# A change to a kernel

A Trainium2 kernel in raw Bass. Each change is traced through the code before it is run; then its result is given, and at the end why.

## The inputs

From the reference program:

~~~python
D_MODEL = 2048
BATCH = 1
SEQ = 512
DEPTH = 1
DEC_BATCH = 8
DEC_SEQ = 4
PAST_LEN = 4096
PAGE_SIZE = 128
HEAD = 128
D_MIX = D_MODEL
D_A = D_MIX // 4
D_B = D_MIX // 4
D_C = D_MIX - D_A - D_B
H_A = D_A // HEAD
DQ_A = HEAD // 2
DV_A = HEAD
H_B = D_B // HEAD
DH_B = HEAD
CMP_BLOCK = 64
N_SEL = 16
WINDOW = 512
H_C = D_C // HEAD
DQK_C = HEAD // 2
DV_C = HEAD
CONV_W = 4
MLSTM_CHUNK = 64
Q_BLOCK = 128
EPS = 1e-6
IN_WIDTHS = (
    H_A * 2 * DQ_A, H_A * 2 * DQ_A, D_A, D_A,
    D_B, 6 * DH_B, 3 * H_B, D_B,
    2 * H_C * DQK_C, D_C, 2 * H_C, D_C, D_C,
)
N_IN = sum(IN_WIDTHS)
kernel_name = 'hybrid_diffattn_nsa_mlstm_step'
_drawn_inputs = setup_inputs
def setup_inputs(seed: int = 0) -> dict:
    key = jax.random.key(seed)
    ks = jax.random.split(key, 32)
    n_pages = PAST_LEN // PAGE_SIZE
    used = DEC_BATCH * n_pages
    n_pool = used + max(1, used // 4)
    win_buf = min(WINDOW, PAST_LEN)
    nrm = jax.random.normal
    inp = {}
    inp['x_prompt'] = nrm(ks[0], (BATCH, SEQ, D_MODEL), jnp.float32)
    inp['x_sample'] = nrm(ks[1], (DEC_BATCH, DEC_SEQ, D_MODEL), jnp.float32)
    inp['cache_a_kv'] = nrm(ks[2], (DEPTH, n_pool, PAGE_SIZE, 2, H_A, HEAD), jnp.float32)
    inp['cache_b_kv'] = nrm(ks[3], (DEPTH, n_pool, PAGE_SIZE, 4, DH_B), jnp.float32)
    inp['state_b_win'] = nrm(ks[4], (DEPTH, DEC_BATCH, win_buf, 2, DH_B), jnp.float32)
    inp['state_c_conv'] = nrm(ks[5], (DEPTH, DEC_BATCH, CONV_W - 1, 2 * H_C * DQK_C), jnp.float32)
    inp['state_c_C'] = 0.1 * nrm(ks[6], (DEPTH, DEC_BATCH, H_C, DV_C, DQK_C), jnp.float32)
    inp['state_c_n'] = 0.1 * nrm(ks[7], (DEPTH, DEC_BATCH, H_C, DQK_C), jnp.float32)
    inp['state_c_m'] = nrm(ks[8], (DEPTH, DEC_BATCH, H_C), jnp.float32)
    perm = jax.random.permutation(ks[9], n_pool)
    inp['page_table'] = perm[:used].reshape(DEC_BATCH, n_pages).astype(jnp.int32)
    inp['norm_g'] = 1.0 + 0.02 * nrm(ks[10], (DEPTH, D_MODEL), jnp.float32)
    inp['w_in'] = nrm(ks[11], (DEPTH, D_MODEL, N_IN), jnp.float32) * D_MODEL ** -0.5
    inp['w_out'] = nrm(ks[12], (DEPTH, D_MIX, D_MODEL), jnp.float32) * D_MIX ** -0.5
    inp['a_qk_g'] = 1.0 + 0.02 * nrm(ks[13], (DEPTH, 2, DQ_A), jnp.float32)
    inp['a_lambda'] = 0.1 * nrm(ks[14], (DEPTH, 4, DQ_A), jnp.float32)
    inp['a_out_g'] = 1.0 + 0.02 * nrm(ks[15], (DEPTH, DV_A), jnp.float32)
    inp['b_qk_g'] = 1.0 + 0.02 * nrm(ks[16], (DEPTH, 4, DH_B), jnp.float32)
    inp['b_cmp_w'] = (1.0 + 0.1 * nrm(ks[17], (DEPTH, 2, CMP_BLOCK), jnp.float32)) / CMP_BLOCK
    inp['c_conv_w'] = nrm(ks[18], (DEPTH, CONV_W, 2 * H_C * DQK_C), jnp.float32) * CONV_W ** -0.5
    inp['c_conv_b'] = 0.02 * nrm(ks[19], (DEPTH, 2 * H_C * DQK_C), jnp.float32)
    gate_noise = 0.1 * nrm(ks[20], (DEPTH, 2, H_C), jnp.float32)
    inp['c_gate_b'] = gate_noise + jnp.array([0.0, 3.0], jnp.float32)[None, :, None]
    inp['c_out_g'] = 1.0 + 0.02 * nrm(ks[21], (DEPTH, DV_C), jnp.float32)
    return inp
def setup_inputs(seed=0):
    import zlib
    import numpy as np
    out = dict(_drawn_inputs(seed))
    spreads = {}
    factors = {'cache_b_kv': 6.674,
     'a_qk_g': 3.63,
     'a_out_g': 8.0,
     'b_qk_g': 4.117,
     'b_cmp_w': 8.0,
     'c_out_g': 8.0}
    for name, (base, spread) in spreads.items():
        noise = np.random.default_rng([zlib.crc32(name.encode()), seed]).standard_normal(out[name].shape)
        drawn = base * np.exp(spread * noise) if base else spread * noise
        out[name] = __import__('jax').numpy.asarray(drawn.astype(out[name].dtype))
    for name, factor in factors.items():
        out[name] = (out[name] * factor).astype(out[name].dtype)
    return out
~~~

## The kernel

This version passes the check below. Parts that the changes do not touch are left out, as marked.

~~~python
from contextlib import ExitStack
import concourse.bass as bass
from concourse import mybir
F32 = mybir.dt.float32
I32 = mybir.dt.int32
F32R = mybir.dt.float32r
ACT = mybir.ActivationFunctionType
ALU = mybir.AluOpType
AX_X = mybir.AxisListType.X
P = 128
D = 2048
KC = D // P
SEQ = 512
DB, DT = 8, 4
NS = DB * DT
ROWS = SEQ + NS
PT = SEQ // P
TILES = [(P * t, P) for t in range(PT)] + [(SEQ, NS)]
N_IN = 7964
# ... lines 20 to 27 left out
WIN = 512
# ... lines 29 to 33 left out
RING, EARLY = 4, 2
# ... lines 35 to 40 left out
C_AZ, C_Z = 4892, [6428, 7452]
T_AQ, T_AK, T_AV, T_BQ, T_KC = 0, 512, 1024, 1536, 2048
T_VC, T_KS, T_VS, T_KW, T_VW = 2176, 2304, 2432, 2560, 2688
TW = 2816
# ... lines 45 to 51 stand in the diff
    + [T_BQ + HEAD * h for h in range(HB)] + [T_KS, T_KW]
class Stage:
    def __init__(self, nc, name, side=None):
        self.nc, self.name, self.stack, self.used = nc, name, ExitStack(), []
# ... lines 56 to 68 left out
    def sem(self, name):
        self.used.append(self.nc.alloc_semaphore(f"{self.name}_{name}"))
        return self.used[-1]
    def sems(self, name, n):
        return [self.sem(f"{name}{i}") for i in range(n)]
class Chain:
    def __init__(self, eng, sem):
        self.eng, self.sem, self.n = eng, sem, 0
# ... lines 77 to 80 left out
class Projection:
    PC, RING, NP = 2, 4, KC // 2
# ... lines 83 to 85 left out
    def __init__(self, nc, d, k, s):
        self.nc, self.d, self.k = nc, d, k
        PC, RING = self.PC, self.RING
# ... lines 89 to 94 left out
        self.xhi = s.sb("xhi", [P, KC, SEQ], F32R)
        self.xlo = s.sb("xlo", [P, KC, SEQ], F32R)
        self.xs = s.sb("xs", [P, KC, NS])
        self.ps = [s.ps(f"ps{i}", [P, SLAB]) for i in range(8)]
        self.w_loaded = s.sems("w_loaded", RING)
# ... lines 100 to 104 left out
        self.pages_loaded = s.sems("pages_loaded", 3)
        self.pages_used = s.sem("pages_used")
        self.pooled_out = s.sem("pooled_out")
        self.product_ready = s.sems("product_ready", 3)
        self.evacuated = s.sems("evacuated", 5)
        self.stored = s.sems("stored", 5)
# ... lines 111 to 125 left out
        return sum(n for _, n in SLABS[j])
# ... lines 127 to 138 left out
        _, ids = self.nc.values_load_multi_w_load_instructions(
            self.table[0:1, 4 * q:4 * q + 4], engines=[mybir.EngineType.SP],
            min_val=0, max_val=self.d.cache_b.shape[0] - 1)
# ... lines 142 to 144 left out
    def store(self, sp, j):
        n, at = self.width(j), sum(self.width(x) for x in range(j))
        for t, (r0, rows) in enumerate(TILES[:PT]):
            sp.wait_ge(self.evacuated[t], j + 1)
            sp.dma_start(self.d.proj[r0:r0 + rows, at:at + n], self.out[:, t, 0:n]).then_inc(self.stored[t], 16)
        sp.wait_ge(self.evacuated[4], j + 1)
        for i in range(4):
            sp.dma_start(self.d.proj[SEQ:ROWS, at + n // 4 * i:at + n // 4 * (i + 1)],
                         self.out4[NS * i:NS * i + NS, 0:n // 4]).then_inc(self.stored[4], 16)
# ... lines 154 to 166 left out
    def sp_end(self, sp):
        self.store(sp, len(SLABS) - 1)
        for t in range(5):
            sp.wait_ge(self.stored[t], (16 if t < PT else 64) * self.stores(len(SLABS)))
# ... lines 171 to 184 left out
    def act_slot(self, act, g):
# ... lines 186 to 196 left out
        if j >= AZ:
            for t in range(5):
# ... lines 199 to 202 left out
                else:
                    self.wait_product(act, j, t)
                    act.wait_ge(self.stored[t], (16 if t < PT else 64) * self.stores(j))
# ... lines 206 to 208 left out
        for t in (1, 3):
# ... lines 210 to 213 left out
            if j:
                act.wait_ge(self.stored[t], 16 * j)
# ... lines 216 to 222 left out
    def dve_slot(self, dve, g):
# ... lines 224 to 244 left out
        for t in (0, 2):
            dve.wait_ge(self.product_ready[t], j + 1)
            if j:
                dve.wait_ge(self.stored[t], 16 * j)
# ... lines 249 to 251 left out
        if j:
            dve.wait_ge(self.stored[4], 64 * j)
# ... lines 254 to 325 left out
class Norms:
    BEGIN = 51
    AQ, AK, BQ, KS, KW, W = 0, 512, 1024, 1536, 1664, 1792
    def __init__(self, nc, d, k, host, x, sq, s):
        self.d, self.k, self.host, self.sq = d, k, host, sq
        flat = x[:].rearrange("p t n -> p (t n)")
        self.rows = [flat[:, self.W * t:self.W * t + self.W] for t in range(5)]
# ... lines 333 to 341 left out
        self.tile_loaded = s.sems("n_tile_loaded", 5)
# ... lines 343 to 353 left out
        self.stored = s.sems("n_stored", 5)
    def heads(self, t):
        rows = TILES[t][1]
# ... lines 357 to 361 left out
    def places(self, t):
        (r0, rows), T = TILES[t], self.rows[t]
        proj = self.d.proj[r0:r0 + rows, :]
# ... lines 365 to 367 left out
    def load(self, pool, t):
        pool.wait_ge(self.host.stored[t], (16 if t < PT else 64) * 6)
        for there, here in self.places(t):
            pool.dma_start(here, there).then_inc(self.tile_loaded[t], 16)
    def store(self, pool, t):
        pool.wait_ge(self.normed, t + 1)
        for there, here in self.places(t):
            pool.dma_start(there, here).then_inc(self.stored[t], 16)
# ... lines 376 to 380 left out
    def pool(self, pool):
# ... lines 382 to 384 left out
        for t, (_, rows) in enumerate(TILES):
# ... lines 386 to 393 left out
        for t in range(5):
            pool.wait_ge(self.stored[t], 48)
# ... lines 396 to 402 left out
        rows = TILES[t][1]
# ... lines 404 to 412 left out
        for v, _, _ in self.heads(t):
# ... lines 414 to 449 left out
def project(nc, d, k, a, end):
    with Stage(nc, "px") as s:
# ... lines 452 to 461 left out
        x_loaded = [s.sems(f"x_loaded{t}", n) for t, n in enumerate(PIECES)]
# ... lines 463 to 476 left out
        def load_x(eng, t, piece):
            r0, rows = TILES[t]
            n = D // PIECES[t]
            eng.dma_start(x[:, t, n * piece:n * piece + n],
                          d.x_prompt[r0:r0 + rows, n * piece:n * piece + n]).then_inc(x_loaded[t][piece], 16)
# ... lines 482 to 613 left out
class SampleBlocks:
    def __init__(self, nc, d, k, s, bank, kept):
# ... lines 616 to 651 left out
        self.stored = s.sem("d_stored")
    def pool_begin(self, pool):
# ... lines 654 to 657 left out
        for h in range(1 - HB, HB):
            pool.affine_select(out=self.same[:], in_=self.same[:], compare_op=ALU.not_equal, fill=1.0,
                               base=DT * h, pattern=[[-1, P]], channel_multiplier=1).then_inc(self.masks_ready, 1)
# ... lines 661 to 668 left out
    def pool_end(self, pool):
        pool.wait_ge(self.out, 1)
        for h in range(HB):
            c = 1536 + HEAD * h
            pool.dma_start(self.d.o_att[SEQ:ROWS, c:c + HEAD], self.o_s[NS * h:NS * h + NS, :]).then_inc(self.stored, 16)
        pool.wait_ge(self.stored, 16 * HB)
    def pe_begin(self, pe):
        pe.wait_ge(self.normed, 1)
        for b in range(DB):
            last = pe.transpose(self.bank[:, NBLK * b:NBLK * b + NBLK], self.kc[:, b, :], self.k.ident[0:NBLK, 0:NBLK])
        last.then_inc(self.turned, 1)
# ... lines 680 to 726 left out
        for _ in range(7):
# ... lines 728 to 745 left out
    def dve(self, dve, row_copied, sample_turns):
        k, bank, st, step = self.k, self.bank, self.st, self.step
        rows = lambda x0, n: k.attS[:, x0:x0 + n, :]
# ... lines 749 to 773 left out
        dve.tensor_copy(self.pdT[:, :, :].rearrange("p h (b x) -> p h b x", x=36)[:, :, :, 0:DT],
# ... lines 775 to 789 left out
        for i in range(4):
            part = slice(32 * i, 32 * i + 16)
            dve.tensor_copy(k.selb[part, :, :, :], bank[part, :].rearrange(
# ... lines 793 to 799 stand in the diff
        self.kc = s.sb("p_kc", [32, HEAD])
        self.sq = s.sb("p_sq", [32, HEAD])
        self.ss = s.sb("p_ss", [32, 3])
# ... lines 803 to 823 left out
    def pe(self, pe, all_turned):
        k, cx, cy = self.k, self.cx, self.cy
        for _ in range(self.BEGIN):
            yield
        pe.wait_ge(*all_turned)
        for p in range(PT):
            for a in range(2):
                c = row_col(T_KC) + HEAD * a
# ... lines 832 to 834 left out
        for _ in range(5):
# ... lines 836 to 847 left out
    def act(self, act):
        k, cx = self.k, self.cx
        for _ in range(self.BEGIN):
# ... lines 851 to 858 left out
        for _ in range(7):
# ... lines 860 to 863 left out
    def dve(self, dve, gain):
        k, cx, cy, st = self.k, self.cx, self.cy, self.st
        step = Chain(dve, self.dve_step)
        for _ in range(self.BEGIN):
# ... lines 868 to 904 left out
def load_group(nc, d, k, sp, m, a, b, wait=None):
    _, pages = nc.values_load_multi_w_load_instructions(
        k.page_rows[0:1, 4 * m:4 * m + 4], engines=[mybir.EngineType.SP],
        min_val=0, max_val=d.cache_b.shape[0] - 1)
    if wait is not None:
        sp.wait_ge(*wait)
    for i in range(4):
        sp.dma_start(a[:, i, :], d.cache_a[bass.ds(pages[i], 1), :, :]
                     .rearrange("a p n -> p (a n)")).then_inc(k.a_loaded[m % RING], 16)
    for i in range(4):
        sp.dma_start(b[:, i, :], d.cache_b[bass.ds(pages[i], 1), :, 256:512]
                     .rearrange("a p n -> p (a n)")).then_inc(k.b_loaded[m % RING], 16)
# ... lines 917 to 950 left out
def prompt_units(tiles):
    units = []
    for t in tiles:
# ... lines 954 to 958 left out
    for u, (t, sec, _, _, p0, vcol) in enumerate(units):
# ... lines 960 to 963 left out
    return units, pvs
def prompt_attend(nc, d, k, out):
    units, pvs = prompt_units(range(EARLY_T))
# ... lines 967 to 973 stand in the diff
    with Stage(nc, "pa") as s:
        e = s.sb("e", [P, 6, WIDE])
        w = s.sb("w", [P, 2, WIDE])
        wT = s.sb("wT", [P, 2, EARLY_T, P])
        causal = s.sb("causal", [P, P])
        nm = s.sb("nm", [P, NU])
        l = s.sb("l", [P, NU])
        r = s.sb("r", [P, NU])
# ... lines 982 to 989 left out
        of_samples = SampleBlocks(nc, d, k, s, s.ps("blocks", [P, 512]), out.kept)
        of_prompt = PromptBlocks(nc, d, k, s, row_banks)
        made = s.sem("made")
        v_loaded = s.sems("v_loaded", 5)
        v_copied = s.sem("v_copied")
        rows_loaded = s.sems("rows_loaded", 10)
# ... lines 996 to 1003 left out
        scaled = s.sem("scaled")
        turned = s.sem("turned")
        copied = s.sem("copied")
# ... lines 1007 to 1013 stand in the diff
        NA = [sum(1 for v in pvs[:i] if v[2] == 0) for i in range(NPV + 1)]
        def maps(i):
            return (pvs[i][0] - 1, pvs[i][0]) if pvs[i][2] == 0 else (pvs[i][0],)
        def tile(t):
            return k.rows_p[:, t, :] if t < PT else k.rows_s[:, :]
        def a_values(t):
            return k.vals[:, t, 0:AV] if t < PT else k.vals_s[:, 0:AV]
        with nc.Block() as block:
            @block.sync
            def _(sp):
                for t in TURNS:
                    r0, rows = TILES[t]
                    for x, (c0, c1) in enumerate(((0, T_AV), (T_BQ, TW))):
                        sp.dma_start(tile(t)[0:rows, row_col(c0):row_col(c0) + c1 - c0],
# ... lines 1028 to 1058 stand in the diff
                pool.memset(causal[:], 0.0).then_inc(made, 1)
                pool.wait_ge(made, 1)
                pool.affine_select(out=causal[:], in_=causal[:], compare_op=ALU.is_ge, fill=NEG,
                                   base=0, pattern=[[-1, P]], channel_multiplier=1).then_inc(made, 1)
# ... lines 1063 to 1065 left out
                of_samples.pool_begin(pool)
                of_prompt.pool(pool)
                for t in TURNS:
                    rows = TILES[t][1]
                    pool.wait_ge(rows_loaded[2 * t + 1], 16)
                    v = k.vals[:, t, AV:] if t < PT else k.vals_s[:, AV:]
                    for x, c in enumerate((T_VS, T_VW)):
                        pool.tensor_copy(v[:, HEAD * x:HEAD * x + HEAD],
                                         tile(t)[0:rows, row_col(c):row_col(c) + HEAD]).then_inc(v_copied, 1)
                decode_masks(pool, k, c_zeroed, c_made)
                out.pool_gates(pool)
                of_samples.pool_end(pool)
            @block.tensor
            def _(pe):
                def turn_rows(t):
                    rows = TILES[t][1]
                    for q in range(NQ):
                        if q % 2 == 0:
                            pe.wait_ge(rows_loaded[2 * t + q // 2], 16)
                        n = NQ * TURNS.index(t) + q
                        if n >= 2:
                            pe.wait_ge(row_copied, n - 1)
                        for c in range(4 * q, min(4 * q + 4, XCH)):
                            last = pe.transpose(row_banks[n % 2][:, (c % 4) * P:(c % 4) * P + rows],
                                                tile(t)[0:rows, row_col(X_COL[c]):row_col(X_COL[c]) + P], k.ident[0:rows, 0:rows])
                        last.then_inc(row_turned, 1)
                def score(i):
# ... lines 1093 to 1095 left out
                    if pair[0] % 16 == 0:
                        pe.wait_ge(row_copied, NQ * (TURNS.index(t) + 1))
# ... lines 1098 to 1119 left out
                def attend(i):
# ... lines 1121 to 1124 left out
                    if sec == 0 and h == 0:
                        pe.wait_ge(v_loaded[t], 16)
                    if sec == 1 and h == 0:
                        pe.wait_ge(v_copied, 2 * TURNS.index(t) + 2)
                    pe.wait_ge(copied, i + 1)
                    for b in range(t + 1):
                        last = pe.matmul(po[c % 2][:, h, :], wT[:, i % 2, b, :],
# ... lines 1132 to 1143 stand in the diff
                    if 2 <= i < NPV + 2:
                        attend(i - 2)
                    if i + 1 < NPV:
                        score(i + 1)
                    for guest in guests:
                        next(guest, None)
                for guest in guests:
                    for _ in guest:
                        pass
            @block.scalar
            def _(act):
# ... lines 1155 to 1163 left out
                def copy_rows(t):
                    r0, rows = TILES[t]
                    for q in range(NQ):
                        n, m = NQ * TURNS.index(t) + q, min(4, XCH - 4 * q)
# ... lines 1168 to 1171 left out
                guests = (of_samples.act(act), of_prompt.act(act))
                of_samples.act_begin(act)
                for i in range(NPV + 3):
                    for t in TURN_AT.get(i, ()):
# ... lines 1176 to 1182 left out
                    for guest in guests:
                        next(guest, None)
                for guest in guests:
                    for _ in guest:
                        pass
            @block.vector
            def _(dve):
# ... lines 1190 to 1194 left out
                def weigh(i):
# ... lines 1196 to 1201 left out
                    if i >= 2 and a >= 2:
                        j = next(x for x in range(NPV) if NA[x] == a - 2 and pvs[x][2] == 0)
# ... lines 1204 to 1218 left out
                def finish(i):
# ... lines 1220 to 1222 left out
                    if c >= 2:
                        dve.wait_ge(stored[c % 2], 16 * (c // 2))
# ... lines 1225 to 1233 left out
                guests = (of_samples.dve(dve, row_copied, NQ), of_prompt.dve(dve, gain))
                of_samples.dve_begin(dve, gain, gain_loaded)
                for u in maps(0):
                    row_max(u)
                for i in range(NPV + 3):
# ... lines 1239 to 1247 left out
                    for guest in guests:
                        next(guest, None)
                for guest in guests:
                    for _ in guest:
# ... lines 1252 to 1257 stand in the diff
        self.NU, self.NSEC = len(self.units), PT + 3 * (PT - EARLY_T)
        self.jobs = [("blocks", t) for t in range(PT)] + [("head", i) for i in range(len(self.pvs))]
        self.job_of = {t: t for t in range(PT)}
        self.job_of.update({PT + v[0]: PT + i for i, v in enumerate(self.pvs)})
        self.scores, self.tp, self.po = banks
        self.e = s.sb("g_e", [P, 2, SEQ])
        self.w = s.sb("g_w", [P, SEQ])
# ... lines 1265 to 1267 left out
        self.nm = s.sb("g_nm", [P, self.NU])
        self.l = s.sb("g_l", [P, self.NU])
        self.r = s.sb("g_r", [P, self.NU])
# ... lines 1271 to 1279 left out
        self.stored = s.sem("g_stored")
    def a_before(self, u):
        return sum(1 for v in self.pvs if v[2] == 0 and v[0] < u)
    def steps(self):
        end = PT + self.NU
# ... lines 1285 to 1291 left out
    def section(self, j):
# ... lines 1293 to 1295 left out
        _, t, sec, h, _ = self.pvs[i]
        return PT + 3 * (t - EARLY_T) + sec, t, sec, h == 3
# ... lines 1298 to 1347 left out
        for s_, t_, v_, _, _ in self.steps():
# ... lines 1349 to 1379 left out
        for s_, t_, _, _, _ in self.steps():
# ... lines 1381 to 1385 left out
    def dve(self, dve):
# ... lines 1387 to 1392 left out
        def weigh(i):
# ... lines 1394 to 1398 left out
            if a:
                dve.wait_ge(self.turned, next(self.turned_of(v[0]) for v in self.pvs
# ... lines 1401 to 1405 left out
        def finish(j):
            c, t, sec, _ = self.section(j)
            dve.wait_ge(self.summed, j + 1)
            if c:
                dve.wait_ge(self.stored, 16 * c)
# ... lines 1411 to 1419 left out
        for s_, _, _, w_, f_ in self.steps():
# ... lines 1421 to 1427 left out
    def pool(self, pool):
        for _, _, _, _, f_ in self.steps():
            yield
            if f_ is not None and self.section(f_)[3]:
                c, t, sec, _ = self.section(f_)
                pool.wait_ge(self.finished, c + 1)
                pool.dma_start(self.d.o_att[P * t:P * t + P, 512 * sec:512 * sec + 512], self.o[:]).then_inc(self.stored, 16)
        pool.wait_ge(self.stored, 16 * self.NSEC)
def decode_attend(nc, d, k, out):
# ... lines 1437 to 1441 left out
    N = len(steps)
# ... lines 1443 to 1446 left out
    turns = [(n, j) for n in range(N) for j in jobs[n]]
    first_turn = [sum(len(x) for x in jobs[:n]) for n in range(N + 1)]
    act_turns = [sum(1 for m, j in turns if m < n and j % 2 == 0) for n in range(N + 1)]
    dve_turns = [sum(1 for m, j in turns if m < n and j % 2 == 1) for n in range(N + 1)]
    a_steps = [n for n in range(N) if steps[n][1] != "win"]
    a_of = {n: a for a, n in enumerate(a_steps)}
    tp_order = []
    for n in range(N + 2):
        own = [("key", n, x) for x in range(len(jobs[n]))] if n < N else []
# ... lines 1456 to 1459 left out
    tp_at = {job: i for i, job in enumerate(tp_order)}
    with Stage(nc, "da") as s:
        pa_ = s.sb("pa", [P, RING - EARLY, 4, 1024])
        pb_ = s.sb("pb", [P, RING - EARLY, 4, 256])
        pa = [k.early_a[r] if r < EARLY else pa_[:, r - EARLY, :, :] for r in range(RING)]
        pb = [k.early_b[r] if r < EARLY else pb_[:, r - EARLY, :, :] for r in range(RING)]
# ... lines 1466 to 1488 left out
        guest = LateTiles(nc, d, k, s, (gs, gt, go))
# ... lines 1490 to 1515 left out
        at = {(b, what, p): n for n, (b, what, p) in enumerate(steps)}
        def a_col(what, p):
            return p if what == "page" else NG
        with nc.Block() as block:
            @block.sync
            def _(sp):
                for n, (b, what, p) in enumerate(steps):
                    if what == "page":
                        m = b * NG + p
                        if m < EARLY:
                            continue
                        old = next((x + 1 for x in range(N) if steps[x][1] == "page"
                                    and steps[x][0] * NG + steps[x][2] == m - RING), None)
                        load_group(nc, d, k, sp, m, pa[m % RING], pb[m % RING], (summed, old) if old else None)
                    elif what == "win":
                        if b:
                            sp.wait_ge(summed, n - G + 1)
                        sp.dma_start(pw[:], d.b_win[b, :, :].rearrange("(i p) n -> p i n", p=P)).then_inc(win_loaded, 16)
                sp.wait_ge(summed, at[DB - 1, "win", 0] + 1)
# ... lines 1535 to 1540 stand in the diff
                for g in range(2):
                    out.load_w(sp, g)
            @block.gpsimd
            def _(pool):
                for _ in guest.pool(pool):
# ... lines 1546 to 1549 left out
            def _(pe):
# ... lines 1551 to 1604 left out
                def turn_p(n):
# ... lines 1606 to 1617 left out
                    pe.wait_ge(biased, min(n + 2, N))
# ... lines 1619 to 1657 left out
                tiles = guest.pe(pe)
                for n in range(N + 2):
                    if n == 1:
                        pe.wait_ge(consts_ready, 1)
                    if 1 <= n <= N:
                        score(n - 1)
# ... lines 1664 to 1679 stand in the diff
                    pass
                for x, (c0, c1) in enumerate(((S0, W0), (W0, NC))):
                    for c in range(c0, c1):
                        pe.wait_ge(last_weighed, c - S0 + 1)
# ... lines 1684 to 1686 left out
            def _(act):
                def copy_turn(n, x):
                    if n >= N or x >= len(jobs[n]) or jobs[n][x] % 2:
# ... lines 1690 to 1742 left out
                def weigh_last():
                    i = (DB - 1) % 2
                    act.wait_ge(weighed, DB)
                    act.wait_ge(o_copied, N)
# ... lines 1747 to 1751 left out
                tiles = guest.act(act)
                for n in range(N + 9):
                    if 3 <= n < N + 3:
                        copy_o(n - 3)
                    if n == N + 1:
                        out.square_c(act, 0, 3, 6, sa)
# ... lines 1758 to 1763 stand in the diff
                    copy_turn(n, 4)
                    if n == N:
                        act.wait_ge(exped_a, len(a_steps))
                        out.square_c(act, 0, 0, 3, sa)
                    if n == N + 1:
                        out.square_c(act, 0, 6, HC, sa)
                        out.square_a(act, 0, 0, 1, sa)
                    if n >= G + 3 and (n - 3) % G == 0 and (n - 3) // G <= DB:
                        b = (n - 3) // G - 1
                        act.wait_ge(centred, b + 1)
# ... lines 1774 to 1780 stand in the diff
                out.square_a(act, 0, 1, HA, sa)
                out.root(act, 0)
                act.wait_ge(last_summed, 1)
                act.activation(os_[:, :, DB - 1, :], go[:, 0:2, :], ACT.Copy)
            @block.vector
            def _(dve):
                step = Chain(dve, dve_step)
                def copy_turn(n, x):
                    if n >= N or x >= len(jobs[n]) or jobs[n][x] % 2 == 0:
# ... lines 1790 to 1891 left out
                out.dve_gains(dve)
                tiles = guest.dve(dve)
                for n in range(N + 10):
# ... lines 1895 to 1907 stand in the diff
def hosted(nc, host, first, last, guest):
    def beats(part, g):
        for _ in range(4 if g % host.NP < host.NP - 1 else 0):
            next(part, None)
    with nc.Block() as block:
        @block.sync
        def _(sp):
            part = guest.sp(sp)
            for g in range(first, last):
                host.sp_slot(sp, g)
# ... lines 1918 to 1920 left out
            if last == host.SLOTS:
                host.sp_end(sp)
        @block.gpsimd
        def _(pool):
            for _ in guest.pool(pool):
                pass
        @block.scalar
        def _(act):
            part = guest.act(act)
            for g in range(first, last):
                host.act_slot(act, g)
# ... lines 1932 to 1935 left out
        def _(dve):
            part = guest.dve(dve)
            for g in range(first, last):
                host.dve_slot(dve, g)
# ... lines 1940 to 1943 left out
        def _(pe):
            part = guest.pe(pe)
            for g in range(first, last):
                host.pe_slot(pe, g, part)
            for _ in part:
                pass
class Convolve:
    JOBS = [("w", 0, h) for h in range(2)] + [("old", 0, h) for h in range(2)] \
        + [("x", t, h) for t in range(5) for h in range(2)]
    N = len(JOBS)
    def __init__(self, nc, d, k, host, s):
        self.d, self.k, self.host = d, k, host
        self.banks = host.ps[5:8]
# ... lines 1957 to 1960 left out
        self.xp = s.sb("xp", [P, 8, SEQ + 3])
        self.xs = s.sb("xs", [P, 8, DB, DT + 3])
        self.sig = s.sb("sig", [P, 2, ROWS])
        self.gin = s.sb("gin", [P, 5, 2 * HC])
        self.gbias = s.sb("gbias", [HC, 2])
        self.t0 = s.sb("t0", [HC, ROWS])
        self.t1 = s.sb("t1", [HC, ROWS])
        self.x_loaded = s.sems("x_loaded", 3)
# ... lines 1969 to 1978 left out
        self.f_exped = s.sem("f_exped")
        self.f_logged = s.sem("f_logged")
        self.k_turned = s.sem("k_turned")
# ... lines 1982 to 1987 stand in the diff
        d, CQ = self.d, C_CQK
        def load_x(t):
            r0, rows = TILES[t]
            if t >= 3:
                sp.wait_ge(self.turned, 4 + 2 * (t - 2))
            sp.dma_start(self.x[0:rows, t % 3, :], d.proj[r0:r0 + rows, CQ:CQ + QKC]).then_inc(self.x_loaded[t % 3], 16)
# ... lines 1994 to 1998 left out
        for t, (r0, rows) in enumerate(TILES):
            sp.wait_ge(self.host.stored[t], (16 if t < PT else 64) * 6)
            sp.dma_start(self.gin[0:rows, t, :], d.proj[r0:r0 + rows, C_CIF:C_CIF + 2 * HC]).then_inc(self.g_loaded, 16)
        for _ in range(12):
            yield
        for t in range(5):
            sp.wait_ge(self.host.stored[t], (16 if t < PT else 64) * 8)
# ... lines 2006 to 2008 left out
        sp.dma_start(d.conv_p, d.proj[SEQ - 3:SEQ, CQ:CQ + QKC]).then_inc(self.stored, 16)
        for b in range(DB):
            r = SEQ + DT * b
            sp.dma_start(d.conv_s[b], d.proj[r + 1:r + DT, CQ:CQ + QKC]).then_inc(self.stored, 16)
        for _ in range(self.START - 12 + 2):
# ... lines 2014 to 2017 left out
            yield
        sp.wait_ge(self.stored, 16 * (DB + 1))
    EARLY, START, TAPS = 3, 24, 24
# ... lines 2021 to 2026 stand in the diff
        for n, (what, t, h) in enumerate(self.JOBS):
            for _ in range(self.pause(n)):
                yield
# ... lines 2030 to 2034 left out
            else:
                pe.wait_ge(self.x_loaded[t % 3], 16 * (t // 3 + 1))
                src, rows = self.x[:, t % 3, :], TILES[t][1]
# ... lines 2038 to 2047 left out
        for a in range(2):
            pe.wait_ge(self.copied, self.N - 1 + a)
# ... lines 2050 to 2058 left out
        for _ in range(self.TAPS + 4 + 2):
            yield
        for t, (r0, rows) in enumerate(TILES):
# ... lines 2062 to 2066 left out
            for c in range(4):
                last = pe.transpose(self.tp(t)[0:rows, c, :], k.qkT[:, 4 + c, r0:r0 + rows], k.ident[:])
            last.then_inc(self.k_turned, 1)
            yield
    def act(self, act):
        k = self.k
        for _ in range(self.START + self.N - 4 + 3):
# ... lines 2074 to 2078 left out
        for _ in range(self.TAPS):
# ... lines 2080 to 2086 left out
    def dve(self, dve):
# ... lines 2088 to 2090 left out
        for n, (what, t, h) in enumerate(self.JOBS):
# ... lines 2092 to 2101 left out
            else:
                ins = dve.tensor_copy(self.xs[:, c, :, 3:3 + DT], tp[:, :, 0:NS].rearrange("p c (b t) -> p c b t", b=DB))
# ... lines 2104 to 2106 left out
        for a in range(2):
            dve.wait_ge(self.g_turned, a + 1)
            dve.tensor_scalar(gates[a][:, 0:SEQ], self.banks[a][0:HC, :], self.gbias[:, a:a + 1], None,
# ... lines 2110 to 2112 left out
        step(dve.tensor_scalar(k.gate_i[:, SEQ:ROWS], self.banks[2][0:HC, 0:NS], self.gbias[:, 0:1], None, ALU.add))
        dve.tensor_scalar(k.gate_f[:, SEQ:ROWS], self.banks[2][0:HC, NS:2 * NS], self.gbias[:, 1:2], None,
# ... lines 2115 to 2118 left out
        dve.wait_ge(self.copied, self.N)
        for x in range(32):
# ... lines 2121 to 2123 left out
            outs = ((k.qkT[:, c, 0:SEQ], self.xp[:, c, j:j + SEQ]),
                    (k.qkT[:, c, SEQ:ROWS].rearrange("p (b t) -> p b t", b=DB), self.xs[:, c, :, j:j + DT]))
# ... lines 2126 to 2144 left out
        for t, (r0, rows) in enumerate(TILES):
# ... lines 2146 to 2150 left out
class PromptMemory:
# ... lines 2152 to 2154 left out
    def __init__(self, nc, d, k, host, s):
        self.d, self.k, self.host = d, k, host
        self.bx, self.by, self.bz = host.ps[5], host.ps[6], host.ps[7]
# ... lines 2158 to 2179 left out
        self.v_loaded = s.sems("v_loaded", 2)
# ... lines 2181 to 2213 left out
    def sp(self, sp):
        d, V = self.d, self.V
        def load_v(c):
            sp.dma_start(self.v[:, c % 2, :, 0:HEAD], d.proj[P * c:P * c + P, C_CV:C_CV + HC * HEAD].rearrange(
                "r (h n) -> r h n", h=HC)).then_inc(self.v_loaded[c % 2], 16)
        for t in range(5):
            sp.wait_ge(self.host.stored[t], (16 if t < PT else 64) * 10)
# ... lines 2221 to 2227 left out
        for _ in range(self.HEADBEATS - 5):
# ... lines 2229 to 2235 left out
        for _ in range(3):
# ... lines 2237 to 2276 left out
    def pe(self, pe):
        k, V = self.k, self.V
        for _ in range(3):
# ... lines 2280 to 2302 left out
        for u, (c, hf) in enumerate(self.UNITS):
# ... lines 2304 to 2314 left out
            pe.wait_ge(self.v_loaded[c % 2], 16 * (c // 2 + 1))
# ... lines 2316 to 2343 left out
        for _ in range(3):
# ... lines 2345 to 2461 left out
class SampleMemory:
    V = HEAD + 1
    START = 8
    def __init__(self, nc, d, k, host, s):
        self.d, self.k = d, k
        self.bx, self.by, self.bz = host.ps[5], host.ps[6], host.ps[7]
# ... lines 2468 to 2499 left out
        self.v_loaded = s.sem("v_loaded")
# ... lines 2501 to 2533 left out
    def sp(self, sp):
# ... lines 2535 to 2541 left out
        sp.dma_start(self.v[:], d.proj[SEQ:ROWS, C_CV:C_CV + HC * HEAD].rearrange("r (h n) -> r h n", h=HC)
                     ).then_inc(self.v_loaded, 16)
        for x in range(4):
            sp.dma_start(self.vq[NS * x:NS * x + NS, :, 0:HEAD], new[:, x, :, :]).then_inc(self.v_loaded, 16)
        for n in range(self.START + 19):
            if n >= 8 and n < 8 + DB:
                sp.dma_start(d.win_s[n - 8, 0:WIN - DT, :], d.b_win[n - 8, DT:WIN, :]).then_inc(self.win_kept, 16)
# ... lines 2549 to 2553 left out
        for _ in range(HC + 2):
# ... lines 2555 to 2563 left out
    def pool(self, pool):
# ... lines 2565 to 2582 left out
        pool.affine_select(out=batch, in_=batch, compare_op=ALU.is_ge, fill=NEG, base=0,
                           pattern=[[-DT, 32], [0, DT]], channel_multiplier=1).then_inc(self.made, 1)
        pool.wait_ge(self.made, 10)
        pool.affine_select(out=self.blk[:], in_=self.blk[:], compare_op=ALU.is_ge, fill=0.0, base=0,
                           pattern=[[-DT, DB]], channel_multiplier=1).then_inc(self.made, 1)
        pool.wait_ge(self.made, 11)
        pool.affine_select(out=self.blk[:], in_=self.blk[:], compare_op=ALU.is_ge, fill=0.0, base=DT - 1,
                           pattern=[[DT, DB]], channel_multiplier=-1).then_inc(self.made, 1)
        yield
    def pe(self, pe):
        k, V = self.k, self.V
        for _ in range(self.START):
# ... lines 2595 to 2624 left out
        for y in range(2):
# ... lines 2626 to 2633 left out
            if y == 0:
                pe.wait_ge(self.v_loaded, 80)
# ... lines 2636 to 2664 left out
        for _ in range(self.START):
# ... lines 2666 to 2669 left out
        for _ in range(DB):
# ... lines 2671 to 2682 left out
    def dve(self, dve):
# ... lines 2684 to 2686 left out
        for _ in range(self.START - 4):
# ... lines 2688 to 2690 left out
        for i in range(DB):
            r = slice(DT * i, DT * i + DT)
            dve.tensor_tensor_scan(self.b[:, r], self.ones[:, 0:DT], k.gates_s[:, 1, r], 0.0, ALU.mult, ALU.add).then_inc(
# ... lines 2694 to 2781 left out
class Output:
# ... lines 2783 to 2786 left out
    RING, AHEAD = 4, 2
    TURN = [0, 1, 2, 3, PT]
# ... lines 2789 to 2791 left out
    def __init__(self, nc, d, k, f):
# ... lines 2793 to 2802 left out
        self.kept = f.sb("kept", [P, 3 * DB * HEAD])
# ... lines 2804 to 2816 left out
        self.hc_loaded = f.sems("hc_loaded", 2)
        self.att_loaded = f.sems("att_loaded", 2)
        self.zab_loaded = f.sems("zab_loaded", 2)
        self.zc_loaded = f.sems("zc_loaded", 2)
        self.w_loaded = f.sems("w_loaded", self.RING)
# ... lines 2822 to 2830 left out
    def load_tile(self, sp, u):
        d, i = self.d, u % 2
        r0, rows = TILES[self.TURN[u]]
        sp.dma_start(self.hc[i][0:rows, :], d.h_c[r0:r0 + rows, :]).then_inc(self.hc_loaded[i], 16)
        sp.dma_start(self.att[i][0:rows, :], d.o_att[r0:r0 + rows, :]).then_inc(self.att_loaded[i], 16)
        sp.dma_start(self.zab[i][0:rows, :], d.proj[r0:r0 + rows, C_AZ:C_AZ + 1024]).then_inc(self.zab_loaded[i], 16)
        for x in range(2):
            sp.dma_start(self.zc[i][0:rows, 512 * x:512 * x + 512],
                         d.proj[r0:r0 + rows, C_Z[x]:C_Z[x] + 512]).then_inc(self.zc_loaded[i], 16)
# ... lines 2840 to 2862 left out
        rows = TILES[t][1]
# ... lines 2864 to 2879 left out
        rows = TILES[t][1]
# ... lines 2881 to 2886 left out
        rows = TILES[t][1]
# ... lines 2888 to 2893 left out
        rows = TILES[t][1]
# ... lines 2895 to 2897 left out
    def run(self):
        nc, d, k, f = self.nc, self.d, self.k, self.f
        NSL, PC, NP, SLOTS, RING, AHEAD, TURN, LAST, LATE, Q = (
            self.NSL, self.PC, self.NP, self.SLOTS, self.RING, self.AHEAD, self.TURN, self.LAST, self.LATE, self.Q)
        first_quad, gain, kept = self.first_quad, self.gain, self.kept
# ... lines 2903 to 2905 left out
        with Stage(nc, "ou") as s:
# ... lines 2907 to 2925 left out
            wx_loaded = s.sems("wx_loaded", 2)
            x_loaded = s.sems("x_loaded", 5)
# ... lines 2928 to 2938 left out
            product_ready = s.sems("product_ready", 3)
            y_ready = s.sems("y_ready", 5)
            stored = s.sems("stored", 5)
# ... lines 2942 to 2951 left out
            with nc.Block() as block:
                @block.sync
                def _(sp):
# ... lines 2955 to 2963 left out
                    def load_x(j, t):
                        r0, rows = TILES[t]
                        if j:
                            sp.wait_ge(stored[t], 16 * j)
                        sp.dma_start(out[:, t, :], d.x_prompt[r0:r0 + rows, SLAB * j:SLAB * j + SLAB]).then_inc(x_loaded[t], 16)
                    def store(j, t):
                        r0, rows = TILES[t]
                        sp.wait_ge(y_ready[t], j + 1)
                        sp.dma_start(d.y_p[r0:r0 + rows, SLAB * j:SLAB * j + SLAB], out[:, t, :]).then_inc(stored[t], 16)
                    def store_samples(j, many):
                        sp.wait_ge(y_ready[PT], many)
                        for i in range(4):
                            sp.dma_start(d.y_s[:, SLAB * j + Q * i:SLAB * j + Q * i + Q],
                                         out4[NS * i:NS * i + NS, j, :]).then_inc(stored[PT], 16)
# ... lines 2978 to 3021 left out
                    for t in range(5):
                        sp.wait_ge(stored[t], (16 if t < PT else 64) * NSL)
# ... lines 3024 to 3324 left out
def attend(nc, d, k, keep):
    with Stage(nc, "mx") as m:
# ... lines 3327 to 3329 left out
        with Stage(nc, "pj") as s:
            host = Projection(nc, d, k, s)
# ... lines 3332 to 3348 left out
        with Stage(nc, "at") as a:
            k.one = a.sb("one", [P, P], F32R)
            k.after = a.sb("after", [P, P], F32R)
# ... lines 3352 to 3367 left out
            k.a_loaded = a.sems("a_loaded", RING)
            k.b_loaded = a.sems("b_loaded", RING)
# ... lines 3370 to 3373 left out
                k.rows_s = p.sb("rows_s", [NS, TW - AV])
# ... lines 3375 to 3401 left out
def build(nc, a, o):
# ... lines 3403 to 3416 left out
    d.a_kv_p = o[2][0, 0].rearrange("t a h d -> t (a h d)")
    d.a_kv_s = o[3][0].rearrange("b t a h d -> (b t) (a h d)")
    d.b_kv_p = o[4][0, 0].rearrange("t a d -> t (a d)")
    d.b_kv_s = o[5][0].rearrange("b t a d -> (b t) (a d)")
    d.win_p = o[6][0, 0].rearrange("t a d -> t (a d)")
    d.win_s = o[7][0].rearrange("b t a d -> b t (a d)")
# ... lines 3423 to 3425 left out
    d.proj = nc.dram_tensor("proj", [ROWS, N_IN], F32).ap()
# ... lines 3427 to 3446 left out
~~~

## The check

Each version is built for the chip and then run in the instruction-level simulator with its race detector on. The run must end, and the outputs must be finite and agree with the reference within bounds. A version can fail by a data race, a semaphore race, a deadlock, NaN or inf, wrong values, a read of memory that it has not written, or a refusal by the build. The simulator fills memory that was never written with NaN and refuses most reads of bytes that still belong to an earlier tile. The race detector takes semaphore waits and drains, with what follows from them, as order. Queue order serves between TensorE's matmuls and transposes, except in the row-tile case below; on another engine it does not order a compute instruction's write after an earlier compute instruction's read, whatever the distance. It also counts as data races, when nothing orders them, two engines on one PSUM bank and 32-partition quadrant, reads included; two matmuls from different row tiles of one tiling mode into one bank and quadrant; and two Pool instructions in which different Q7 cores both read or both write the same 16 partitions, the cores being counted from each operand's start partition. A wait on an engine's compute instruction covers its earlier compute instructions. Most reads of SBUF or PSUM bytes last written under another tensor's name are refused, padding included.

## Change 1, to the kernel above

~~~diff
--- before.py
+++ after.py
@@ -45,7 +45,7 @@
 AV = 512
 def row_col(c):
     return c if c < T_AV else c - AV
-EARLY_T = 2
+EARLY_T = 1
 X_AQ, X_AK, X_BQ, X_KS, X_KW = 0, 4, 8, 12, 13
 XCH = 14
 X_COL = [T_AQ + HEAD * h for h in range(HA)] + [T_AK + HEAD * h for h in range(HA)] \
@@ -793,7 +793,7 @@
                 "p (b g i j) -> p b g i j", b=DB, g=PAGES // 4, i=4)[:, :, :, i, :]).then_inc(self.bias_out, 1)
         yield
 class PromptBlocks:
-    BEGIN = 9
+    BEGIN = 5
     def __init__(self, nc, d, k, s, banks):
         self.d, self.k = d, k
         self.cx, self.cy = banks
@@ -967,7 +967,7 @@
     NU, NPV = len(units), len(pvs)
     NSEC = 3 * EARLY_T
     WIDE = P * EARLY_T
-    TURN_AT = {0: (4, 0), 2: (1,), 4: (2,), 6: (3,)}
+    TURN_AT = {0: (4, 0), 1: (1,), 3: (2,), 4: (3,)}
     TURNS = [t for i in sorted(TURN_AT) for t in TURN_AT[i]]
     BANKS = 2
     NQ = -(-XCH // 4)
@@ -1007,7 +1007,6 @@
         summed = s.sem("summed")
         finished = s.sem("finished")
         stored = s.sems("stored", 2)
-        kept = s.sem("kept")
         table_loaded = s.sem("table_loaded")
         c_zeroed = s.sem("c_zeroed")
         c_made = s.sem("c_made")
@@ -1028,31 +1027,16 @@
                                      d.proj[r0:r0 + rows, c0:c1]).then_inc(rows_loaded[2 * t + x], 16)
                     sp.dma_start(a_values(t), d.proj[r0:r0 + rows, T_AV:T_BQ]).then_inc(v_loaded[t], 16)
                 sp.dma_start(k.page_rows[:], d.page_table.rearrange("(a b) n -> a (b n)", a=1)).then_inc(table_loaded, 16)
-                for t in TURNS:
-                    r0, rows = TILES[t]
-                    a, b, q0 = (d.a_kv_p, d.b_kv_p, r0) if t < PT else (d.a_kv_s, d.b_kv_s, 0)
-                    for x in range(2):
-                        sp.wait_ge(rows_loaded[2 * t + x], 16)
-                    sp.wait_ge(v_loaded[t], 16)
-                    sp.dma_start(a[q0:q0 + rows, 0:T_AV - T_AK], tile(t)[0:rows, T_AK:T_AV]).then_inc(kept, 16)
-                    sp.dma_start(a[q0:q0 + rows, T_AV - T_AK:T_BQ - T_AK], a_values(t)).then_inc(kept, 16)
-                    sp.dma_start(b[q0:q0 + rows, :], tile(t)[0:rows, row_col(T_KC):row_col(T_KW)]).then_inc(kept, 16)
-                    if t < PT:
-                        sp.dma_start(d.win_p[q0:q0 + rows, :], tile(t)[0:rows, row_col(T_KW):row_col(TW)]).then_inc(kept, 16)
-                for b in range(DB):
-                    sp.dma_start(d.win_s[b, WIN - DT:WIN, :], k.rows_s[DT * b:DT * b + DT, row_col(T_KW):row_col(TW)]).then_inc(kept, 16)
                 sp.wait_ge(table_loaded, 16)
+                for m in range(EARLY):
+                    load_group(nc, d, k, sp, m, k.early_a[m], k.early_b[m])
                 for c in range(NSEC):
                     t, sec = c // 3, c % 3
-                    if c in (2, 3):
-                        m = c - 2
-                        load_group(nc, d, k, sp, m, k.early_a[m], k.early_b[m])
                     sp.wait_ge(finished, c + 1)
                     sp.dma_start(d.o_att[P * t:P * t + P, 512 * sec:512 * sec + 512],
                                  o[:, c % 2, :]).then_inc(stored[c % 2], 16)
                 for b in range(2):
-                    sp.wait_ge(stored[b], 8 * NSEC)
-                sp.wait_ge(kept, 16 * (4 * PT + 3 + DB))
+                    sp.wait_ge(stored[b], 16 * ((NSEC + 1 - b) // 2))
             @block.gpsimd
             def _(pool):
                 pool.dma_start(gain[:], d.b_qk_g[1, :].partition_broadcast(NBLK)).then_inc(gain_loaded, 16)
@@ -1132,12 +1116,12 @@
                                          k.vals[:, b, vcol:vcol + HEAD], start=(b == 0), stop=(b == t))
                     last.then_inc(summed, 1)
                 guests = (of_samples.pe(pe), of_prompt.pe(pe, (row_copied, NQ * 5)))
-                of_samples.pe_begin(pe)
                 pe.wait_ge(made, 4)
                 for i in range(NPV + 3):
                     for t in TURN_AT.get(i, ()):
                         turn_rows(t)
                     if i == 0:
+                        of_samples.pe_begin(pe)
                         score(0)
                     if 1 <= i <= NPV:
                         turn(i - 1)
@@ -1252,6 +1236,9 @@
                         pass
 class LateTiles:
     FROM = 2
+    def turns_of(self, n, N):
+        whole = 2 * (PT + self.NU) + 5
+        return whole * (n - self.FROM + 1) // (N - self.FROM) - whole * (n - self.FROM) // (N - self.FROM)
     def __init__(self, nc, d, k, s, banks):
         self.d, self.k = d, k
         self.units, self.pvs = prompt_units(range(EARLY_T, PT))
@@ -1535,6 +1522,8 @@
                 out.load_w(sp, 2)
                 sp.wait_ge(guest.stored, 16 * PT)
                 for u in range(2):
+                    if u:
+                        sp.wait_ge(guest.stored, 16 * (PT + 3))
                     sp.wait_ge(summed, at[DB - 1, "page", NG - RING + u] + 1)
                     out.load_tile(sp, u)
                 sp.wait_ge(scored_b, N)
@@ -1664,16 +1653,19 @@
                     own = len(jobs[n]) if n < N else 0
                     for x in range(min(2, own)):
                         turn(n, x)
-                    if n >= guest.FROM:
+                    for _ in range(guest.turns_of(n, N) if guest.FROM <= n < N else 0):
                         next(tiles, None)
                     if n >= 2:
                         turn_p(n - 2)
                     for x in range(2, min(3, own)):
                         turn(n, x)
-                    if n >= guest.FROM:
+                    if guest.FROM <= n < N and guest.turns_of(n, N) == 1:
                         next(tiles, None)
                     for x in range(3, own):
                         turn(n, x)
+                    if guest.FROM <= n < N and guest.turns_of(n, N) == 2:
+                        next(tiles, None)
+                        next(tiles, None)
                     if n >= 2:
                         values(n - 2)
                 for _ in tiles:
@@ -1758,6 +1750,8 @@
                     copy_turn(n, 0)
                     if 1 <= n <= N:
                         softmax(n - 1)
+                    if guest.FROM <= n < N and guest.turns_of(n, N) == 2:
+                        next(tiles, None)
                     copy_turn(n, 2)
                     if 2 <= n < N + 2:
                         copy_p(n - 2)
@@ -1774,7 +1768,7 @@
                         act.activation(wt[:, b % 2, :], wt[:, b % 2, :], ACT.Exp).then_inc(weighed, 1)
                         if b == DB - 1:
                             weigh_last()
-                    if n >= guest.FROM:
+                    if guest.FROM <= n < N:
                         next(tiles, None)
                 for _ in tiles:
                     pass
@@ -1895,13 +1889,15 @@
                     if 1 <= n <= N:
                         row_max(n - 1)
                     copy_turn(n, 1)
+                    if guest.FROM <= n < N and guest.turns_of(n, N) == 2:
+                        next(tiles, None)
                     if 2 <= n < N + 2:
                         copy_p(n - 2)
                     copy_turn(n, 3)
                     part = (n - 3) % G
                     if n >= G + 3 and part < 7 and (n - 3) // G <= DB:
                         finish((n - 3) // G - 1, part)
-                    if n >= guest.FROM:
+                    if guest.FROM <= n < N:
                         next(tiles, None)
                 for _ in tiles:
                     pass
@@ -1982,6 +1978,7 @@
         self.k_copied = s.sem("k_copied")
         self.dve_step = s.sem("dve_step")
         self.stored = s.sem("stored")
+        self.kept = s.sem("kept")
     def tp(self, n):
         return self.banks[n % 2][:, :].rearrange("p (c r) -> p c r", c=4)
     def sp(self, sp):
@@ -2021,6 +2018,21 @@
     def pause(self, n):
         return self.EARLY if n == 0 else self.START - self.EARLY - 4 if n == 4 else 0
     def pool(self, pool):
+        d = self.d
+        moves = []
+        for r0, rows in TILES[:PT]:
+            moves += [(d.a_kv_p[r0:r0 + rows, :], d.proj[r0:r0 + rows, T_AK:T_BQ]),
+                      (d.b_kv_p[r0:r0 + rows, :], d.proj[r0:r0 + rows, T_KC:T_KW]),
+                      (d.win_p[r0:r0 + rows, :], d.proj[r0:r0 + rows, T_KW:TW])]
+        moves += [(d.a_kv_s, d.proj[SEQ:ROWS, T_AK:T_BQ]), (d.b_kv_s, d.proj[SEQ:ROWS, T_KC:T_KW]),
+                  (d.win_s[:, WIN - DT:WIN, :], d.proj[SEQ:ROWS, T_KW:TW].rearrange("(b t) n -> b t n", t=DT))]
+        for t in range(5):
+            pool.wait_ge(self.host.stored[t], (16 if t < PT else 64) * 6)
+        for n, (there, here) in enumerate(moves):
+            if n >= 2:
+                pool.wait_ge(self.kept, 16 * (n - 1))
+            pool.dma_start(there, here).then_inc(self.kept, 16)
+        pool.wait_ge(self.kept, 16 * len(moves))
         return iter(())
     def pe(self, pe):
         k = self.k
~~~

### Trace

1. The hunks in order.
 - `EARLY_T` 2→1: sizes `e`, `w`, `wT`, the units, `NSEC`, `WIDE`.
 - `PromptBlocks.BEGIN` 9→5.
 - `TURN_AT` becomes {0:(4,0), 1:(1,), 3:(2,), 4:(3,)}.
 - `prompt_attend`: the semaphore `kept` goes.
 - SP block: cache stores go, `load_group` moves ahead of the section loop, the final `stored` waits change.
 - PE: `of_samples.pe_begin` moves behind `turn_rows` of i=0.
 - `LateTiles.turns_of` is new.
 - `decode_attend` SP: extra wait on `guest.stored`.
 - PE, ACT and DVE in decode: the number and place of `next(tiles)`.
 - `Convolve`: new semaphore `kept`; `pool` issues 15 DRAM to DRAM copies.

2. `EARLY_T`=1. Tile 0 has 8 units in section A and 4 in each of two more, so NU=16, and the pvs are 12. `NSEC`=3, `WIDE`=128, `wT` is [128,2,1,128]. `attend` uses `wT[:, i % 2, b, :]` with b in range(1): in range. `LateTiles` takes tiles 1..3: 48 units, sections 4+9=13. Its `e` and `w` are SEQ wide, enough for 256 columns of tile 1. `nm`, `l`, `r` grow by 16 floats each; the prompt buffers shrink.

3. Final waits in `prompt_attend`. Sections c=0,1,2 add to `stored[0]`, `stored[1]`, `stored[0]`. The new count `16 * ((NSEC + 1 - b) // 2)` gives 16·2=32 for b=0 and 16·(3//2)=16 for b=1. Both are the full totals. The old `8 * NSEC` would be 24, so the alteration is needed and right. DVE's reuse wait at c=2 is `stored[0]`≥16; section 2's store waits `finished`≥3, which follows that wait, so only one increment can meet it.

4. Does `BEGIN`=5 outrun the turns? `TURNS`=[4,0,1,2,3]; the last `turn_rows(3)` is issued at i=4, before that iteration's guests. The guest passes its fifth yield at the call in i=5, where it waits `row_copied`≥NQ·5=20. ACT and PE share `TURN_AT`, so ACT copies tile 3 at i=4 too. `score` for tile 0 waits NQ·2=8, and tiles 4 and 0 are both turned at i=0. Closed.

5. `pe_begin` now follows `turn_rows(4)` and `turn_rows(0)`. From n=2 PE waits `row_copied`≥n-1, which ACT supplies after `of_samples.act_begin(act)`. Could ACT be held there by something PE issues later? `pe_begin` itself waits `self.normed`≥1, so the preparation of `kc` precedes PE's transposes. The body of `act_begin` is left out; nothing printed makes it wait on `turned`. No fault is shown.

6. Early groups. `load_group` for m=0,1 follows `sp.wait_ge(table_loaded, 16)`, so `page_rows` has landed. It adds 64 to `a_loaded[m]` and `b_loaded[m]`; the same DMAs ran before, only after `finished`. Decode skips m<EARLY, so no count changes. The allocation of `early_a` is left out; no printed line of this block reads or writes it otherwise.

7. Removing the SP cache stores removes readers of `rows_p`, `rows_s`, `vals` and `vals_s`, and the wait `16 * (4 * PT + 3 + DB)` that counted them goes too. The waits on `rows_loaded` in the other engines remain, and PE's on `v_loaded` for tile 0. The outputs must now come from `Convolve.pool`.

8. Decode SP. `LateTiles` finishes blocks as sections 0..3, then tile 1 as sections 4..6. `load_tile(sp, 1)` reads all `o_att` columns of tile 1: the wait 16·(4+3)=112 covers the block store and the three section stores. DVE's `finish` waits `stored`≥16·c before section c, and Pool stores after `finished`≥c+1, so increments are serial. `load_tile(sp, 0)` needs blocks of tile 0, which the wait for 64 covers, and the prompt stage's stores, which were waited. SP has issued every page group by then, so the longer wait holds no load that the guests need.

9. Guest pacing. whole=2·(4+48)+5=109. The telescoping quotient sums to 109 over n=FROM..N-1. ACT: once at the end plus once when the value is 2. DVE the same. PE for value 1: 1+1=2; for value 2: 2+2=4. PE thus keeps two calls to each one of ACT and DVE, as the old lines had (2 against 1). A value of 3 or 0 would break that; with DB=8 and at least NG=8 pages plus a window step per batch, N≥72, so 109/(N-2) lies below 2, and it stays above 1 unless N passes 111. The step list is left out. After the loop every engine drains `tiles`. The inner waits of the guests are left out, so no cycle can be shown there.

10. `Convolve.pool` widths. `T_AK:T_BQ` is 512..1536, 1024 columns, keys then values, as the two old stores placed them. `T_KC:T_KW` is 2048..2560, 512 columns. `T_KW:TW` is 256. `win_s[:, 508:512, :]` is [8,4,256] and the source view matches it. DRAM to DRAM on the Pool queue, no cast: legal. The waits `host.stored[t]`≥96 (384 for t=4) are the ones that `Convolve.sp` uses for slab data. Whether `Norms` has stored its normed columns before this block starts is in left-out lines; its own Pool program waits `self.stored[t]`≥48.

11. The waits on `kept`. moves has 4·3+3=15 entries. The loop:
 - n=0: DMA 0 issued, +16, no wait.
 - n=1: DMA 1 issued, +16, no wait. Two DMAs in flight on one semaphore.
 - n=2: `pool.wait_ge(self.kept, 16 * (n - 1))` is ≥16. Up to 32 can arrive, from DMA 0 and DMA 1.
 - n=8: ≥112, with eight DMAs issued, up to 128.
 - n=14: ≥208 with 14 issued, up to 224.
 - end: ≥240 is the full total.
 
 Is DMA 0 ordered before DMA 1? Both come from Pool without a wait between them. The Trainium skill's page on DMA says that completion is not in issue order, and that nothing orders DMAs over the 16 engines. It also says that two DMAs in flight on one semaphore let a wait pass on the later one's engine completions. So the wait for 16 can be met by increments of DMA 1 as well as of DMA 0. That is a wait which different increments can meet.

12. Does anything soften step 11? The destinations are disjoint and the sources only read, so no wrong value follows from the early pass: the wait merely throttles. The detector, however, judges the wait itself. Elsewhere in the printed code streams with several DMAs in flight use one semaphore per slot (`stored[c % 2]`, `x_loaded[t % 3]`) or wait for the whole total (`16 * (DB + 1)`, `v_loaded` 80). The partial wait here has neither.

13. Weighing. The counts, shapes and the early-tile split close by printed lines. The partial waits on `kept` from n=2 to n=14 are ambiguous on every schedule, and this block runs before the attention stages. The left-out parts of `act_begin` and the guest pacing remain lesser possibilities, met later. The forecast is a semaphore race on `kept` in `Convolve.pool`.

Verdict before the run: it fails with a semaphore race (chance of passing: 17 in 100).

### Result

The version failed with a semaphore race.

~~~text
SemaphoreRace: Pool (I-7904) waits for semaphore $153 cv_kept >= 16, which can be met by Pool (I-7901) (incremented it to 16) and also by Pool (I-7902) (incremented it to 32): on hardware the wait may pass after either.
~~~

## Trying a fix

Step 11 found this: `cv_kept` >= 16 is its n=2 wait, and I-7901 and I-7902 are DMAs 0 and 1. The repair must leave one DMA in flight per semaphore. Alternating two semaphores keeps the depth of two, including for n=3 to 14.

~~~diff
--- before.py
+++ after.py
@@ -1979,5 +1979,5 @@
         self.dve_step = s.sem("dve_step")
         self.stored = s.sem("stored")
-        self.kept = s.sem("kept")
+        self.kept = s.sems("kept", 2)
     def tp(self, n):
         return self.banks[n % 2][:, :].rearrange("p (c r) -> p c r", c=4)
@@ -2031,7 +2031,8 @@
         for n, (there, here) in enumerate(moves):
             if n >= 2:
-                pool.wait_ge(self.kept, 16 * (n - 1))
-            pool.dma_start(there, here).then_inc(self.kept, 16)
-        pool.wait_ge(self.kept, 16 * len(moves))
+                pool.wait_ge(self.kept[n % 2], 16 * (n // 2))
+            pool.dma_start(there, here).then_inc(self.kept[n % 2], 16)
+        for i in range(2):
+            pool.wait_ge(self.kept[i], 16 * ((len(moves) + 1 - i) // 2))
         return iter(())
     def pe(self, pe):
~~~

Before copy n, its semaphore has received exactly n // 2 increments of 16, all waited for, so only one copy can meet each wait. The 15 copies end at 128 and 112, which the last waits name. The cost is one more semaphore. The main risk is a fault hidden so far in the attention stages: the moved `pe_begin`, `BEGIN` at 5 or the decode guest pacing, whose bodies are partly left out. Chance of passing: 74 in 100.

The patched version passed the check.

The pass confirms that with two alternating semaphores no wait of `Convolve.pool` can be met by two copies, and that the early-tile split and the guest pacing bring no second fault; the patched version was not run on a chip. The patch cures the fault. Copy n is issued only after copy n-2 has landed, so the depth of two stays, at the price of one more semaphore. Nothing of the change is given up. The try's sentence that the repair must leave one DMA in flight per semaphore is too strict: with the partial waits dropped, the closing wait for the full total could be met in one way only, but then nothing would limit the copies in flight.

## Why change 1 failed

An increment that a wait did not count, and that could meet it in place of a counted one, is safe only when it is ordered after that wait or after the counted increments; the second copy's was neither. Before the change `kept` had one wait, for its full total of 16·27.

On a chip the early pass can happen too, but by the code it does no harm. Destinations are disjoint, sources are only read, and the failing version's closing wait covers every copy.

The trace in hindsight. Step 11 decided it, by counting the copies in flight against each wait. Step 12 rightly added that the early pass only loosens a throttle, since the full total is awaited at the end.

Steps 5, 6, 9 and 10 rested partly on left-out lines: the body of `act_begin`, the allocation of `early_a`, the decode step list, and the end of `Norms`. The patched version keeps all of that code unaltered and passes, so those doubts closed for the checker.

To carry over. When DMA copies are throttled by a running count on one semaphore, check whether a second copy is issued before the first is awaited; if so, and nothing else orders the two increments, a wait that counts one copy and not the other can be met by either. Give each copy in flight its own semaphore, or wait for the full total.
